# A change to a kernel

A Trainium2 kernel in raw Bass. Each change is traced through the code before it is run; then its result is given, and at the end why.

## The inputs

From the reference program:

~~~python
D_MODEL = 1024
BATCH = 1
SEQ = 512
DEPTH = 2
GRID_W = 64
CTX_LEN = 256
MIX_WIDTH = D_MODEL
RET_WIDTH = MIX_WIDTH // 2
RET_HEADS = 8
RET_HEAD_DIM = RET_WIDTH // RET_HEADS
FOURIER_WIDTH = MIX_WIDTH // 4
FOURIER_GROUPS = 4
CONV_WIDTH = MIX_WIDTH // 4
CONV_GROUPS = 4
CHUNK = 128
ROPE_BASE = 10000.0
FFN_HIDDEN = ((8 * D_MODEL // 3 + 127) // 128) * 128
EPS = 1e-6
Q0 = 0
K0 = Q0 + RET_WIDTH
V0 = K0 + RET_WIDTH
G0 = V0 + RET_WIDTH
F0 = G0 + RET_WIDTH
CB0 = F0 + FOURIER_WIDTH
CC0 = CB0 + CONV_WIDTH
CH0 = CC0 + CONV_WIDTH
IN_WIDTH = CH0 + CONV_WIDTH
kernel_name = 'hybrid_retention_fourier_shortconv_dit'
_drawn_inputs = setup_inputs
def setup_inputs(seed: int = 0) -> dict:
    key = jax.random.key(seed)
    ks = jax.random.split(key, 14)
    f32 = jnp.float32
    def nrm(k, shape, scale):
        return jax.random.normal(k, shape, f32) * scale
    base = np.log(2.0 ** (5.0 + np.arange(RET_HEADS)) - 1.0).astype(np.float32)
    return {
        'x': nrm(ks[0], (BATCH, SEQ, D_MODEL), 1.0),
        'c': nrm(ks[1], (BATCH, D_MODEL), 1.0),
        'ctx': nrm(ks[2], (BATCH, CTX_LEN, D_MODEL), 1.0),
        'c_ctx': nrm(ks[3], (D_MODEL,), 1.0),
        'w_mod': nrm(ks[4], (DEPTH, D_MODEL, 6 * D_MODEL), D_MODEL ** -0.5),
        'b_mod': nrm(ks[5], (DEPTH, 6 * D_MODEL), 0.02),
        'w_in': nrm(ks[6], (DEPTH, D_MODEL, IN_WIDTH), D_MODEL ** -0.5),
        'ret_decay_logit': jnp.asarray(base) + nrm(ks[7], (DEPTH, 2, RET_HEADS), 0.1),
        'mix_conv_w': nrm(ks[8], (DEPTH, 3, CONV_WIDTH), 3 ** -0.5),
        'w_out': nrm(ks[9], (DEPTH, MIX_WIDTH, D_MODEL), MIX_WIDTH ** -0.5),
        'ffn_w_up': nrm(ks[10], (DEPTH, D_MODEL, 2 * FFN_HIDDEN), D_MODEL ** -0.5),
        'ffn_conv_w': nrm(ks[11], (DEPTH, 3, 2 * FFN_HIDDEN), 3 ** -0.5),
        'ffn_w_down': nrm(ks[12], (DEPTH, FFN_HIDDEN, D_MODEL), FFN_HIDDEN ** -0.5),
        'final_norm_g': 1.0 + nrm(ks[13], (D_MODEL,), 0.05),
    }
def setup_inputs(seed=0):
    import zlib
    import numpy as np
    out = dict(_drawn_inputs(seed))
    spreads = {}
    factors = {}
    for name, (base, spread) in spreads.items():
        noise = np.random.default_rng([zlib.crc32(name.encode()), seed]).standard_normal(out[name].shape)
        drawn = base * np.exp(spread * noise) if base else spread * noise
        out[name] = __import__('jax').numpy.asarray(drawn.astype(out[name].dtype))
    for name, factor in factors.items():
        out[name] = (out[name] * factor).astype(out[name].dtype)
    return out
~~~

## The kernel

This version passes the check below. Parts that the changes do not touch are left out, as marked.

~~~python
import concourse.bass as bass
from concourse import mybir
from concourse.alu_op_type import AluOpType as ALU
import numpy as np
P = 128
T, C = 512, 256
TC = T + C
D = 1024
KB = D // P
DEPTH = 2
H, HD = 8, 64
HB = H * HD // P
CH = 128
# ... lines 14 to 22 left out
GRID_W = 64
# ... lines 24 to 26 left out
CG = 32
# ... lines 28 to 68 left out
NORMS = ["n2_0", "n1_1", "n2_1", "final"]
def group_tokens(a, b):
    return (b - a) // (P // CG)
def norm_parts(name):
    return [(0, 0, T), (1, T, TC)] if name in NORMS[:2] else [(0, 0, C), (0, C, T)]
# ... lines 74 to 77 left out
NT = 5
# ... lines 79 to 92 left out
MODS_AT.update({PLAN[0, "down", g] + j: n for g, pair in ((0, (2, 1)), (1, (2, 1)), (2, (2, 1)))
                for j in range(KB - 2 * (g == 2)) for n in (pair[j % 2],)})
# ... lines 95 to 97 left out
MIXER_LEAD = KB
MIXER_TAIL = 4
STATE_SHARE = 2
# ... lines 101 to 103 left out
def retention_plan(l):
    c0, c1 = NLC, NLC + 1
    items = [("state", (c0, None, 4), (c1, None, 4)), ("state", (c1, 4, 0), (c0, 4, 3))]
    if l == 0:
        items += [("chunk", c0, T, slice(HD, P), 4), ("chunk", c1, T + CH, slice(0, HD), 4)]
    pairs = [("state", (c, c, c + 1), (NLC - 1 - c, NLC - 1 - c, NLC - 2 - c)) for c in range(NLC - 1)]
    chunk = [("chunk", c, c * CH, slice(0, P), c) for c in range(NLC)]
# ... lines 111 to 113 left out
def query_directions(rows):
    return [d for d in range(2) if rows.start <= HD * d < rows.stop]
def mixer_plan(l):
# ... lines 117 to 119 left out
    for item in order:
# ... lines 121 to 128 left out
        steps.append([("roots",) + item[1:]])
# ... lines 130 to 132 left out
    spread, shares = len(tiles) - MIXER_LEAD - MIXER_TAIL, [STATE_SHARE if s[0][0] == "state" else 1 for s in steps]
    for n, step in enumerate(steps):
        upto = MIXER_LEAD + spread * sum(shares[:n + 1]) // sum(shares)
# ... lines 136 to 139 left out
def build_program(nc, io):
# ... lines 141 to 149 left out
    x = new("x", [P, KB, TC])
    h_hi = new("h_hi", [P, KB, TC], f32r)
    h_lo = new("h_lo", [P, KB, TC], f32r)
# ... lines 153 to 161 left out
    ident, small = ident_small[:, 0:P], ident_small[:, P:P + 12]
    head_sum, head_row = ident_small[:, P + 12:P + 12 + CG], ident_small[:, P + 44:P + 172]
# ... lines 164 to 169 left out
    vec_w = {"bmod": n_mod, "ffnw": DEPTH * 2 * NHB * 3, "mixw": DEPTH * FB * 3, "fng": KB, "logit": DEPTH * 24}
# ... lines 171 to 180 left out
    roots = new("roots", [P, 2, CH])
    both_roots = roots[:, :, :].rearrange("p a b -> p (a b)")
    ct = new("ct", [P, TC])
    work = top[0]
    assert work + 92160 <= nc.sbuf_usable_end, (work + 92160, nc.sbuf_usable_end)
    Y = at("Y", [P, KB, TC], work)
    kT = at("kT", [P, HB, TC], work + 24576)
    ktok = at("ktok", [P, NLC + NCC, 4 * P], work + 36864)
    vtok = at("vtok", [P, NLC + NCC, 4 * P], work + 49152)
    z = at("z", [P, FB, TC], work + 61440)
# ... lines 191 to 203 left out
    sg = [at(f"sg{i}", [P, TC], work + 61440 + 3072 * i) for i in range(2)]
    hid_hi = at("hid_hi", [P, max(GROUPS), TC], work, f32r)
    hid_lo = at("hid_lo", [P, max(GROUPS), TC], work + 24576, f32r)
    tv = at("tv", [P, TC], work + 49152)
    tg = at("tg", [P, TC], work + 52224)
    expo = at("expo", [P, 6, CH], work + 55296)
    sq = [at(f"sq{i}", [P, TC], work + 61440 + 3072 * i) for i in range(2)]
    nt = [at(f"nt{i}", [P, TC], work + 83968 + 3072 * i) for i in range(2)]
    nt_ring = nt + [tv, tg, at("nt4", [P, TC], work + 24576 + 3072 * (KB - 1))]
    fin = at("fin", [P, KB, T], work)
    sq_sum = at("sq_sum", [P, TC], work + 58368)
    sq_ring = [sq_sum, sq[0], sq[1], nt[0]]
    start_slot = [at(f"start_slot{i}", [P, KB, 2 * P], work + 8192 * i) for i in range(START_SLOTS)]
    start_rows = [at(f"start_rows{i}", [P, 2 * P], work + 49152 + 1024 * i) for i in range(2)]
    c_cols = at("c_cols", [P, KB, CG], work + 51200)
    pair = [nc.alloc_psum_tensor(f"pair{i}", [P, 1024], fp32) for i in range(2)]
    aux_all = nc.alloc_psum_tensor("aux", [P, 2048], fp32)
    aux01, aux23 = aux_all[:, 0:1024], aux_all[:, 1024:2048]
# ... lines 222 to 227 stand in the diff
    def vz(n, d):
        return vz_early[2 * n + d] if n < VALUES_EARLY else vz_late[d]
    V_ORDER = [0, 1, 4, 5, 2, 3]
    def key_bank(c):
        return aux((c + 2) % 4)
    def in_halves(p, ncol):
        return pair[p][:, :].rearrange("p (i c) -> p i c", i=2)[:, :, 0:HALF] if ncol == TC else pair[p][:, 0:ncol]
    def halves(ap, ncol):
        return ap.rearrange("p (i c) -> p i c", i=2) if ncol == TC else ap
    def pieces(a, b, ncol):
        if ncol < TC:
# ... lines 239 to 244 left out
    def vec(name, i):
        return vecs[:, vec_at[name] + i:vec_at[name] + i + 1]
    def vec_dyn(name, i):
        return vecs[:, bass.ds(i + vec_at[name], 1)]
    def mod(l, st, kind, b):
        i = mod_col(l, kind, b)
        return modv[:, st, i:i + 1]
# ... lines 252 to 267 left out
    out_ready, out_stored = sem("out_ready"), sem("out_stored")
# ... lines 269 to 271 left out
    S = []
# ... lines 273 to 279 left out
    norms = {n: {k: sem(f"{k}_{n}") for k in ("sq_ready", "sq_added", "nt_ready", "hi_ready", "h_ready")
                 + (("sums_done", "rs_ready", "rinv_ready", "rbc_ready", "odd_sq_ready", "sq_summed")
# ... lines 282 to 284 left out
    for k in ("sums_done", "rs_ready", "rinv_ready", "rbc_ready"):
# ... lines 286 to 288 left out
    def layer_cols(l):
        return [(0, 0, T), (1, T, TC)] if l == 0 else [(0, 0, T)]
# ... lines 291 to 294 left out
    with block:
        @block.sync
        def _(sp):
# ... lines 298 to 329 left out
            for s in range(2, 3 * HB + 2):
                sp.wait_ge(split, 4 * (s - 1))
                load_slab(s, s % 2)
                if s == 2:
                    for i, name in enumerate(("c", "c_ctx")):
                        sp.dma_start(c_b[:, i, :], io[name].to_broadcast([P, D])).then_inc(c_loaded, 16)
# ... lines 336 to 388 left out
            for part, (_, a, b) in enumerate(norm_parts("final")):
                for k in range(KB):
                    sp.wait_ge(out_ready, KB * part + k + 1)
                    sp.dma_start(io["out"][k, :, a:b], fin[:, k, a:b]).then_inc(out_stored, 16)
            sp.wait_ge(out_stored, 16 * 2 * KB)
        @block.gpsimd
        def _(pool):
# ... lines 396 to 398 left out
            def split_half(s, half):
# ... lines 400 to 409 left out
                nc.gpsimd.tensor_scalar(w_hi[p][:, a:b], raw[p][:, a:b], 1.0, 1.0, ALU.mult, ALU.mult).then_inc(split, 1)
# ... lines 411 to 413 left out
            def lows(name):
                for part, (_, a, b) in enumerate(norm_parts(name)):
                    for k in POOL_LOWS[part]:
                        n = KB * part + k
                        pool.wait_ge(norms[name]["hi_ready"], n + 1)
                        nc.gpsimd.tensor_tensor(h_lo[:, k, a:b], nt_ring[n % NT][:, a:b], h_hi[:, k, a:b].bitcast(fp32),
# ... lines 420 to 427 left out
        def _(act):
# ... lines 429 to 435 left out
            def decays(l):
# ... lines 437 to 445 left out
                for d in range(2):
# ... lines 447 to 450 left out
                    nc.scalar.activation(zeta[:, d, :], ld[:, o + 8 * d:o + 8 * d + 8], ACT.Exp,
                                         scale=small[:, 2 + d:3 + d]).then_inc(s["decay_exp"], 1)
                for d in range(2):
                    r = slice(HD * d, HD * d + HD)
                    nc.scalar.activation(cdec[r, :], ld[r, o + 8 * d:o + 8 * d + 8], ACT.Exp, scale=float(CH))\
                        .then_inc(s["decay_exp"], 1)
            def move_start_rows(b):
# ... lines 458 to 460 left out
                nc.scalar.activation(start_rows[b % 2][:, :], aux(0)[:, 0:2 * P], ACT.Copy).then_inc(start_rows_ready, 1)
            def norm(name, ncol, l, sh, x_ready):
                s = norms[name]
                nc.scalar.activation(root_probe[:, :], eps[:, :], ACT.Sqrt)
# ... lines 465 to 470 left out
                w = group_tokens(0, ncol)
                nc.scalar.activation(both_roots[:, 0:w], aux(2)[:, 0:w], ACT.Sqrt, bias=eps[:, 0:1], scale=1.0 / D)\
                    .then_inc(s["rs_ready"], 1)
                move_start_rows(0)
                if sh is None:
                    return
                cols = [(0, 0, T)] + ([(1, T, TC)] if ncol == TC else [])
                for k in range(KB):
                    for st, a, b in cols:
                        act.wait_ge(s["nt_ready"], len(cols) * k + st + 1)
                        nc.scalar.activation(h_hi[:, k, a:b], nt[k % 2][:, a:b], ACT.Identity,
                                             bias=mod(l, st, sh, k)).then_inc(s["hi_ready"], 1)
# ... lines 483 to 486 left out
            def norm_in_parts(name, first, sh, x_ready):
                s, l, at_ = norms[name], 0 if name == "n2_0" else 1, 2 * NORMS.index(name)
                (_, _, mid), (_, _, ncol) = parts = norm_parts(name)
                def square(k, a, b):
                    if k >= 3:
                        act.wait_ge(s["sq_added"], k - 2)
                    nc.scalar.activation((sq[k % 2] if k else sq_sum)[:, a:b], x[:, k, a:b], ACT.Square)\
                        .then_inc(s["sq_ready"], 1)
                def root(part):
                    w = group_tokens(*parts[part][1:])
                    act.wait_ge(s["sums_done"], at_ + part + 1)
                    nc.scalar.activation(roots[:, part, 0:w], aux(3)[:, part * P:part * P + w], ACT.Sqrt,
                                         bias=eps[:, 0:1], scale=1.0 / D).then_inc(s["rs_ready"], 1)
                def high(part, k):
                    st, a, b = parts[part]
                    n = KB * part + k
                    act.wait_ge(s["nt_ready"], n + 1)
                    made = nt_ring[n % NT][:, a:b]
                    if k in POOL_LOWS[part]:
                        nc.scalar.activation(made, made, ACT.Identity, bias=mod(l, st, sh, k)).then_inc(shifted, 1)
                        act.wait_ge(shifted, pool_lows_before(name, part, k) + 1)
                        nc.scalar.activation(h_hi[:, k, a:b], made, ACT.Copy).then_inc(s["hi_ready"], 1)
                        return
                    nc.scalar.activation(h_hi[:, k, a:b], made, ACT.Identity, bias=mod(l, st, sh, k))\
                        .then_inc(s["hi_ready"], 1)
                for k in range(KB - 2):
                    x_ready(k)
                    if k == 0:
                        nc.scalar.activation(root_probe[:, :], eps[:, :], ACT.Sqrt)
                    square(k, 0, ncol)
                for k in (KB - 2, KB - 1):
                    act.wait_ge(part_added, at_ + k - (KB - 3))
# ... lines 519 to 522 left out
                if sh is not None:
# ... lines 524 to 527 left out
                if sh is None:
# ... lines 529 to 536 left out
            def x_after(first_slab, ctx):
                def ready(k):
                    act.wait_ge(*drained_by(first_slab + k))
                    if ctx is not None:
                        act.wait_ge(ctx[0], ctx[1] + k + 1)
                return ready
            for l in range(DEPTH):
# ... lines 544 to 546 left out
                if l == 0:
                    norm("n1_0", TC, 0, SH1, lambda k: act.wait_ge(x_loaded[k // 2], 16))
                else:
                    norm_in_parts("n1_1", PLAN[0, "down", 2], SH1, x_after(PLAN[0, "down", 2], (S[0]["x2_ctx"], 2 * KB)))
                def copy_out(slab, dst, ncol):
# ... lines 552 to 554 left out
                    nc.scalar.activation(dst if by_stream else halves(dst, ncol),
                                         pair[p][:, 0:ncol] if by_stream else in_halves(p, ncol), ACT.Copy)\
# ... lines 557 to 578 left out
                for j in range(HB):
                    copy_out(k_slab(l, j), kT[:, j, :], TC)
# ... lines 581 to 607 left out
                for step in mixer_plan(l):
# ... lines 609 to 620 left out
                    elif step[0] == "out":
                        col = step[2]
                        act.wait_ge(s["o_done"], n + 1)
                        nc.scalar.activation(Y[:, 0:HB, col:col + CH], by_block(aux(2)), ACT.Copy)\
                            .then_inc(s["o_copied"], 1)
                        nc.scalar.activation(osq[:, :, :], by_block(aux(2)), ACT.Square).then_inc(s["osq_ready"], 1)
                    elif step[0] == "sums":
                        act.wait_ge(s["hsum_done"], n + 1)
                        nc.scalar.activation(roots[:, 0, :], aux(3)[:, 0:CH], ACT.Sqrt, bias=eps[:, 0:1], scale=1.0 / HD)\
                            .then_inc(s["hrs_ready"], 1)
                        n += 1
                if l == 0:
                    act.wait_ge(s["o_ready"], n)
                    for i, name in enumerate(("c", "c_ctx")):
                        act.dma_start(c_b[:, i, :], io[name].to_broadcast([P, D])).then_inc(c_loaded, 16)
# ... lines 636 to 646 left out
                for n in range(dft_slabs(l)):
                    act.wait_ge(s["G_done"], n + 1)
                    nc.scalar.activation(G_hi[:, n, :], aux(n % 2), ACT.Copy).then_inc(s["G_hi_ready"], 1)
# ... lines 650 to 661 left out
                for g, n in enumerate(GROUPS):
                    s0 = PLAN[l, "up", g]
                    def hidden(i, first):
                        by_stream = l == 0 and first
                        def made(p):
                            return pair[p][:, 0:nlat] if by_stream else in_halves(p, nlat)
# ... lines 668 to 687 left out
            norm_in_parts("final", PLAN[1, "down", 2], None, x_after(PLAN[1, "down", 2], None))
        @block.vector
        def _(dve):
            steps = [0]
            def chain(ins, base=None):
                steps[0] += 1
                ins.then_inc(dve_chain, 1)
                dve.wait_ge(dve_chain, steps[0] if base is None else base + steps[0])
            def mod_dots(slab, col, acc, used, scratch=aux01):
                for st in range(2):
                    chain(nc.vector.tensor_tensor_reduce(out=scratch[:, :], in0=slab, in1=c_b[:, st, :], scale=1.0,
                                                         scalar=0.0, op0=ALU.mult, op1=ALU.add,
                                                         accum_out=mod_acc[:, acc, st:st + 1]), mod_dots.base)
                nc.vector.tensor_tensor(modv[:, :, bass.ds(col, 1)], mod_acc[:, acc, :].unsqueeze(2),
                                        vec_dyn("bmod", col).unsqueeze(1).to_broadcast([P, 2, 1]), ALU.add)\
# ... lines 703 to 712 left out
            def log_decays():
                lg = vecs[:, vec_at["logit"]:vec_at["logit"] + DEPTH * 24]
                ya, yb, yc = ldt[:, 0, :], ldt[:, 1, :], ldt[:, 2, :]
                chain(nc.vector.tensor_scalar(yb, lg, -1.0, None, ALU.mult))
# ... lines 717 to 720 left out
                chain(nc.vector.tensor_tensor(ya, ya, yb, ALU.mult))
                chain(nc.vector.tensor_tensor(yb, ya, ya, ALU.mult))
                chain(nc.vector.tensor_scalar(yc, yb, 1.0 / 17, None, ALU.mult))
                for k in range(15, 1, -2):
                    chain(nc.vector.scalar_tensor_tensor(yc, yc, 1.0 / k, yb, ALU.add, ALU.mult))
                chain(nc.vector.scalar_tensor_tensor(yc, yc, 1.0, ya, ALU.add, ALU.mult))
                chain(nc.vector.tensor_scalar(yb, lg, 0.0, None, ALU.min))
                nc.vector.scalar_tensor_tensor(ld[:, :], yc, -2.0, yb, ALU.mult, ALU.add).then_inc(ld_ready, 1)
            def decays(l):
                s = S[l]
                dve.wait_ge(s["decay_exp"], 28)
                for p in range(2):
                    chain(nc.vector.tensor_tensor(mask[:, p, :, :], mask[:, p, :, :],
                                                  expo[:, 1:2, :].to_broadcast([P, 4, CH]), ALU.mult))
                    chain(nc.vector.tensor_tensor(eb[:, p, :, :], eb[:, p, :, :],
                                                  expo[:, 3:4, :].to_broadcast([P, 4, CH]), ALU.mult))
                    chain(nc.vector.tensor_tensor(mask[:, p, :, :], mask[:, p, :, :], eb[:, p, :, :], ALU.add))
                nc.vector.tensor_scalar(zeta[:, :, :], zeta[:, :, :], HD ** -0.5, None, ALU.mult)\
                    .then_inc(s["decay_ready"], 1)
                dve.wait_ge(s["decay_ready"], 1)
            def add_square(name, ncol, p, k):
                s = norms[name]
                dve.wait_ge(s["sq_ready"], k + 1)
                if type(k) is not int or k > 1:
# ... lines 745 to 747 left out
            def norm(name, ncol, l, sc, sh):
                s = norms[name]
                cols = [(0, 0, T)] + ([(1, T, TC)] if ncol == TC else [])
                for k in range(1, KB, 2):
# ... lines 752 to 754 left out
                    nc.vector.tensor_tensor(sq_ring[k % 4][:, 0:ncol], x[:, k, 0:ncol], x[:, k, 0:ncol], ALU.mult)\
                        .then_inc(s["odd_sq_ready"], 1)
                dve.wait_ge(s["rs_ready"], 1)
                at_ = 0
                for _, a, b in cols:
                    w = group_tokens(a, b)
                    nc.vector.reciprocal(both_roots[:, at_:at_ + w], both_roots[:, at_:at_ + w]).then_inc(s["rinv_ready"], 1)
                    at_ += w
                if name == "n1_0":
                    dve.wait_ge(first_loaded, 16 * 2)
                def first_mods(b):
                    dve.wait_ge(start_turned, b + 1)
                    for kind, one in ((0, 1.0), (1, 0.0)):
                        i = kind * KB + b
                        nc.vector.scalar_tensor_tensor(
                            modv[:, :, i:i + 1], aux(1)[:, 4 * b + 2 * kind:4 * b + 2 * kind + 2].unsqueeze(2), one,
                            vecs[:, vec_at["bmod"] + i:vec_at["bmod"] + i + 1].unsqueeze(1).to_broadcast([P, 2, 1]),
                            ALU.add, ALU.add).then_inc(start_ready, 1)
                    dve.wait_ge(start_ready, 2 * b + 2)
                def scale(k):
                    if name == "n1_0":
                        first_mods(k)
# ... lines 777 to 789 stand in the diff
                        nc.vector.scalar_tensor_tensor(h_lo[:, k, a:b], nt[k % 2][:, a:b], mod(l, st, sh, k),
                                                       h_hi[:, k, a:b].bitcast(fp32), ALU.add, ALU.subtract)\
                            .then_inc(s["h_ready"], 1)
                for k in range(KB):
                    if k > 1:
                        dve.wait_ge(s["h_ready"], len(cols) * (k - 1))
                    scale(k)
                    low(k)
            def norm_in_parts(name, first, kind, sc, sh, mods=None, mods_in=None):
                s, at_ = norms[name], 2 * NORMS.index(name)
# ... lines 800 to 803 left out
                def update(k, part, ins_sem):
                    st, a, b = parts[part]
                    nc.vector.scalar_tensor_tensor(x[:, k, a:b], pair[k % 2][:, a:b], mod(lx, st, kind, k), x[:, k, a:b],
                                                   ALU.mult, ALU.add).then_inc(ins_sem, 1)
# ... lines 808 to 813 left out
                def invert(part):
                    w = group_tokens(*parts[part][1:])
                    dve.wait_ge(s["rs_ready"], at_ + part + 1)
                    nc.vector.reciprocal(roots[:, part, 0:w], roots[:, part, 0:w]).then_inc(s["rinv_ready"], 1)
                def scale(part, k):
                    st, a, b = parts[part]
                    if k == 0:
                        dve.wait_ge(s["rbc_ready"], at_ + part + 1)
# ... lines 822 to 829 stand in the diff
                    nc.vector.scalar_tensor_tensor(h_lo[:, k, a:b], nt_ring[(KB * part + k) % NT][:, a:b], mod(l, st, sh, k),
                                                   h_hi[:, k, a:b].bitcast(fp32), ALU.add, ALU.subtract)\
                        .then_inc(s["h_ready"], 1)
                def finish(part, k):
# ... lines 834 to 841 stand in the diff
                        mod_dots(mod_slot[k % 2][:, :], MOD_START + mods + k, k % 2, mod_used)
                    if k == KB - 2:
                        add_square(name, ncol, (k - 1) % 2, k - 1)
                    dve.wait_ge(part_done, at_ + k - (KB - 3))
                    update(k, 0, part_added)
                add_part(KB - 2, 0, KB - 1)
                if mods_in is not None:
                    mods_in()
# ... lines 850 to 853 left out
                if sc is None:
# ... lines 855 to 860 left out
                if sc is None:
# ... lines 862 to 870 left out
                for k in (3, None, 4, 5, None, 6, None, 7):
                    if k is None:
# ... lines 873 to 886 left out
            for l in range(DEPTH):
# ... lines 888 to 890 left out
                if l == 0:
                    norm("n1_0", TC, 0, SC1, SH1)
                def rope(buf, unit):
                    p = unit % 2
                    dve.wait_ge(rot_loaded[p], 64 * (l * HB + unit // 2 + 1))
                    chain(nc.vector.tensor_tensor(rot[p][:, :], rot[p][:, :], rope_sin[:, :], ALU.mult))
                    chain(nc.vector.tensor_tensor(buf, buf, rope_cos[:, :], ALU.mult))
# ... lines 898 to 921 left out
                def convolution(b):
                    w = [vec("mixw", (l * FB + b) * 3 + t) for t in range(3)]
# ... lines 924 to 926 left out
                    chain(nc.vector.tensor_scalar(ct[:, 0:nlat], z[:, b, 0:nlat], w[1], None, ALU.mult))
                    for _, a0, a1 in cols:
                        chain(nc.vector.scalar_tensor_tensor(ct[:, a0 + 1:a1], z[:, b, a0:a1 - 1], w[0],
                                                             ct[:, a0 + 1:a1], ALU.mult, ALU.add))
                        chain(nc.vector.scalar_tensor_tensor(ct[:, a0:a1 - 1], z[:, b, a0 + 1:a1], w[2],
                                                             ct[:, a0:a1 - 1], ALU.mult, ALU.add))
                    dve.wait_ge(*drained_by(PLAN[l, "cbf"] + 2 * b))
                    nc.vector.tensor_tensor(Y[:, 6 + b, 0:nlat], Y[:, 6 + b, 0:nlat], ct[:, 0:nlat], ALU.mult)\
# ... lines 935 to 944 left out
                def scaled_values(n):
                    for d in range(2):
                        nc.vector.tensor_tensor(vz(n, d)[:, :, :],
                                                vtok[:, pairs[n][1 + d][0], :].rearrange("p (h e) -> p h e", h=H),
                                                zeta[:, d, :].unsqueeze(2).to_broadcast([P, H, HD]), ALU.mult)\
                            .then_inc(s["vz_ready"], 1)
                def decayed(n):
                    for d, (_, prev, to) in enumerate(pairs[n][1:]):
                        r = slice(HD * d, HD * d + HD)
                        chain(nc.vector.tensor_tensor(state[r, to, :, :], state[r, prev, :, :],
                                                      cdec[r, :].unsqueeze(2).to_broadcast([HD, H, HD]), ALU.mult))
                chunks = [item for item in retention_plan(l) if item[0] == "chunk"]
                def decayed_queries(n):
                    _, _, col, rows, _ = chunks[n]
                    for d in query_directions(rows):
                        for hh in range(2):
                            to, r = slice(HD * d, HD * d + HD), slice(HD * hh, HD * hh + HD)
                            nc.vector.tensor_tensor(qxi[to, hh, :, :], Y[r, 0:HB, col:col + CH], xi[r, d, :, :], ALU.mult)\
# ... lines 963 to 977 left out
                for item in mixer_plan(l):
                    if item[0] == "tile":
                        _, phase, j, k = item
                        if k == KB - 1 and phase == "cch" and j % 2:
# ... lines 982 to 984 left out
                            nc.vector.tensor_tensor(halves(z[:, b, 0:nlat], nlat), in_halves(1, nlat), halves(z[:, b, 0:nlat], nlat),
                                                    ALU.mult)\
# ... lines 987 to 996 left out
                    if item[0] == "state":
                        n_state += 1
                        dve.wait_ge(s["u_done"], n_state)
                        U = aux(3).rearrange("p (h e) -> p h e", h=H)
# ... lines 1001 to 1018 left out
                    name, c, col, rows, slot = item
# ... lines 1020 to 1032 left out
                    elif name == "sums":
                        dve.wait_ge(s["hrs_ready"], n_chunk + 1)
                        nc.vector.reciprocal(roots[:, 1, :], roots[:, 0, :]).then_inc(s["hrinv_ready"], 1)
                    elif name == "roots":
                        dve.wait_ge(s["hbc_done"], n_chunk + 1)
                        dve.wait_ge(s["o_copied"], n_chunk + 1)
                        nc.vector.tensor_tensor(q, one_of_each, q, ALU.mult).then_inc(s["o_ready"], 1)
# ... lines 1040 to 1072 left out
                for b in range(FB):
                    nc.vector.scalar_tensor_tensor(
                        Y[:, 4 + b, 0:T].rearrange("p (t s) -> p t s", s=2),
                        small[:, 4:6].unsqueeze(1).to_broadcast([P, T // 2, 2]), mid[:, b:b + 1],
                        aux(2 + b).rearrange("p (t s) -> p t s", s=2), ALU.mult, ALU.add).then_inc(s["four_ready"], 1)
# ... lines 1078 to 1084 left out
                def residual(first, kind, ctx_ready, ctx_before=0, m=None, counts=None, name=None):
# ... lines 1086 to 1090 left out
                    def two_blocks(i):
                        for p in range(2):
                            if counts:
                                at_ = 2 * i + p
# ... lines 1095 to 1098 left out
                            for st, a0, a1 in reversed(cols):
# ... lines 1100 to 1103 left out
                                ins.then_inc(drained[p] if st == 0 else ctx_ready, 1)
# ... lines 1105 to 1125 left out
                for g, n in enumerate(GROUPS):
                    s0 = PLAN[l, "up", g]
                    def hidden_block(i, base, by_stream):
# ... lines 1129 to 1151 left out
                        nc.vector.tensor_tensor(tv[:, 0:nlat], tv[:, 0:nlat], tg[:, 0:nlat], ALU.mult)\
# ... lines 1153 to 1169 left out
                    residual(PLAN[l, "down", g], G2, s.get("x2_ctx"), g * KB if l == 0 else 0, m, counts,
                             None if g < len(GROUPS) - 1 else "final" if l else "n1_1")
# ... lines 1172 to 1180 left out
                else:
                    norm_in_parts("final", PLAN[1, "down", 2], G2, None, None)
        @block.tensor
        def _(pe):
            def products(out, cols, w, x_hi, x_lo, first, last, lo_ready):
                wh, wl = w
                for k, (wt, xt) in enumerate(((wh, x_hi), (wl, x_hi), (wh, x_lo))):
                    if k == 2 and lo_ready is not None:
# ... lines 1189 to 1194 left out
            def begin(p, s, uses):
                pe.wait_ge(split, 4 * s + 2)
                if uses is not None:
                    pe.wait_ge(drained[p], uses)
            def tile(p, s, n, order, hi, lo, cols, ready):
# ... lines 1200 to 1202 left out
                hi_ready, lo_ready = ready(n) if ready is not None else (None, None)
                if hi_ready is not None:
                    pe.wait_ge(*hi_ready)
                t = slice(n * P, n * P + P)
                ins = products(pair[p], cols, (w_hi[p][:, t], w_lo[p][:, t]), hi[:, k, :], lo[:, k, :],
# ... lines 1208 to 1221 left out
            def high_weights_first(s, order, hi, lo, cols, ready):
                pe.wait_ge(split, 4 * s + 1)
                pe.wait_ge(drained[0], pair_uses(s))
                for kind, blocks in ((0, range(4)), (2, range(2)), (1, range(4)), (2, range(2, 4))):
                    if kind == 1:
                        pe.wait_ge(split, 4 * s + 2)
                    for n in blocks:
# ... lines 1229 to 1231 left out
                        for a, b in cols:
                            place = BANK if a == HALF else a
                            ins = nc.tensor.matmul(pair[0][:, place:place + b - a], wt[0][:, n * P:n * P + P],
# ... lines 1235 to 1246 left out
            def start_mods(b):
# ... lines 1248 to 1250 left out
                for k in range(KB):
                    g = k % 4 * CG
                    ins = nc.tensor.matmul(aux(0)[g:g + CG, 0:2 * P], c_cols[:, k, :], start_slot[start_place(b)][:, k, :],
                                           start=k < 4, stop=k >= 4)
                ins.then_inc(start_used, 1)
            def keep_busy(n):
                for _ in range(n):
                    nc.tensor.matmul(pair[0][:, 0:2 * P], x[:, 0, 0:P], x[:, 1, 0:2 * P], start=True, stop=True)
            def turn_mods(b):
# ... lines 1260 to 1262 left out
                for kind in range(2):
                    ins = nc.tensor.matmul(aux(1)[:, 4 * b + 2 * kind:4 * b + 2 * kind + 2],
                                           start_rows[b % 2][:, kind * P:kind * P + P], small[:, 6:8], start=True, stop=True)
# ... lines 1266 to 1271 left out
            def sum_squares(name, k):
                s, at_ = norms[name], 0
                pe.wait_ge(s["odd_sq_ready"] if k % 2 else s["sq_ready"], k // 2 + 1)
                for st, a, b in layer_cols(0):
                    w = group_tokens(a, b)
                    for g in range(P // CG):
                        ins = nc.tensor.matmul(aux(2)[g * CG:g * CG + CG, at_:at_ + w], ones[:, 0:1].to_broadcast([P, CG]),
                                               sq_ring[k % 4][:, a + g * w:a + g * w + w], start=k == 0 and st == 0,
                                               stop=k == KB - 1, skip_group_check=True)
                    at_ += w
                ins.then_inc(s["sq_summed"] if k < KB - 1 else s["sums_done"], 1)
            def part_tile(p, s, n, order, hi, lo, name, part, ready, halves_=(0, 1, 2)):
# ... lines 1284 to 1288 left out
                hi_ready, lo_ready = ready(part, n) if ready is not None else (None, None)
                if hi_ready is not None and 0 in halves_:
                    pe.wait_ge(*hi_ready)
                w = slice(n * P, n * P + P)
                for j in halves_:
                    wt, xt = ((w_hi, hi), (w_lo, hi), (w_hi, lo))[j]
                    if j == 2 and lo_ready is not None:
                        pe.wait_ge(*lo_ready)
                    ins = nc.tensor.matmul(pair[p][:, a:b], wt[p][:, w], xt[:, k, a:b], start=opens and j == 0,
# ... lines 1298 to 1301 left out
                    elif n == len(order) - 1:
                        ins.then_inc(done, 1)
                return ins
            def part_sums(name, part):
                s = norms[name]
                _, a, b = norm_parts(name)[part]
                for i, (buf, wait) in enumerate(((sq_sum, (s["sq_added"], KB - 2 + part)),
                                                 (sq[1], (s["sq_ready"], KB + 2 * part)))):
                    pe.wait_ge(*wait)
                    w = group_tokens(a, b)
                    for g in range(P // CG):
                        ins = nc.tensor.matmul(aux(3)[g * CG:g * CG + CG, part * P:part * P + w],
# ... lines 1314 to 1330 stand in the diff
                slabs(first + 2, KB // 2 - 2, *rest)
                s0, at_ = first + KB - 2, 2 * NORMS.index(name)
                one = (order, hi, lo, name)
                for p in range(2):
                    begin(p, s0 + p, pair_uses(s0))
                    for n in range(len(order)):
                        ins = part_tile(p, s0 + p, n, *one, 0, None)
                    ins.then_inc(part_done, 1)
                for p in range(2):
                    pe.wait_ge(part_added, at_ + p + 1)
# ... lines 1341 to 1348 left out
                if name == "final":
# ... lines 1350 to 1367 left out
                    if n >= LOW_LAG:
                        p, k = turns[n - LOW_LAG]
                        part_tile(p, first + p, k, *one, 0, ready, (2,))
                for p, k in in_turns(KB, KB):
                    part_tile(p, first + p, k, *one, 1, ready)
            def spread_roots(name, ncol):
                s = norms[name]
                at_ = 0
# ... lines 1376 to 1382 stand in the diff
            for l in range(DEPTH):
                s = S[l]
                both, lat = [(0, HALF), (HALF, TC)], [(0, T)]
                cols = both if l == 0 else lat
                n1, n2 = norms[f"n1_{l}"], norms[f"n2_{l}"]
                if l == 0:
                    pe.wait_ge(x_loaded[0], 16)
# ... lines 1390 to 1399 left out
                    spread_roots("n1_0", TC)
# ... lines 1401 to 1422 left out
                def values(j):
                    slab_ = v_slab(l, j)
                    pe.wait_ge(split, 4 * slab_ + 2)
                    if j == 0:
                        pe.wait_ge(*drained_by(k_slab(l, 1)))
                        pe.wait_ge(n1["nt_ready"], 2 * KB)
                    for half in range(2):
                        if half:
                            pe.wait_ge(split, 4 * slab_ + 4)
                        k, w = 2 * j + half, slice(half * 4 * P, (half + 1) * 4 * P)
                        for c in range(NLC + NCC):
                            t = slice(c * P, c * P + P)
# ... lines 1435 to 1462 left out
                def channels(n):
                    if n >= 2:
                        pe.wait_ge(s["G_split"], n - 1)
                    bank = aux(n % 2)
# ... lines 1467 to 1483 left out
                for item in mixer_plan(l):
# ... lines 1485 to 1491 left out
                    if item[0] == "state":
# ... lines 1493 to 1497 left out
                        for hd in range(H):
                            for d in range(2):
                                ins = nc.tensor.matmul(aux(3)[HD * d:HD * d + HD, hd * HD:hd * HD + HD],
# ... lines 1501 to 1512 left out
                    name, c, col, rows, slot = item
                    if name == "scores":
# ... lines 1515 to 1521 left out
                        for b in range(HB):
                            for hh in range(2):
                                r = slice(HD * hh, HD * hh + HD)
                                ins = nc.tensor.matmul(aux(hh)[:, b * CH:b * CH + CH], kT[r, b, col:col + CH],
                                                       Y[r, b, col:col + CH], start=True, stop=True)
                        ins.then_inc(s["scores_done"], 1)
                    elif name == "out":
                        n_queries += 2 * len(query_directions(rows))
# ... lines 1530 to 1535 left out
                        for b in range(HB):
                            for hh in range(2):
                                nc.tensor.matmul(aux(2)[HD * hh:HD * hh + HD, b * CH:b * CH + CH],
                                                 state[rows, slot, 2 * b + hh, :], qxi[rows, hh, b, :],
                                                 start=b == 0, stop=True, skip_group_check=b > 0)
                        for b in range(HB):
                            for hh in range(2):
                                r = slice(HD * hh, HD * hh + HD)
                                ins = nc.tensor.matmul(aux(2)[r, b * CH:b * CH + CH],
# ... lines 1545 to 1615 left out
def tables():
# ... lines 1617 to 1619 left out
    rows = T // GRID_W
# ... lines 1621 to 1645 left out
    both = np.concatenate([np.cos(th), -np.sin(th)], axis=1) / np.sqrt(n)
# ... lines 1647 to 1655 left out
def kernel(x, c, ctx, c_ctx, w_mod, b_mod, w_in, ret_decay_logit, mix_conv_w, w_out, ffn_w_up, ffn_conv_w,
# ... lines 1657 to 1692 left out
    fng = np.asarray(final_norm_g).reshape(KB, P).T
# ... lines 1694 to 1715 left out
~~~

## The check

Each version is built for the chip and then run in the instruction-level simulator with its race detector on. The run must end, and the outputs must be finite and agree with the reference within bounds. A version can fail by a data race, a semaphore race, a deadlock, NaN or inf, wrong values, a read of memory that it has not written, or a refusal by the build. The simulator fills memory that was never written with NaN and refuses most reads of bytes that still belong to an earlier tile.

## Change 1, to the kernel above

~~~diff
--- before.py
+++ after.py
@@ -222,6 +222,10 @@
     one_of_each = aux_all[:, :].rearrange("p (b i) -> p b i", b=4)[:, :, 0:CH]
     def aux(i):
         return aux_all[:, i * 512:i * 512 + 512]
+    def spread_place(part, w):
+        return aux_all[:, :].rearrange("p (b i) -> p b i", b=4)[:, :, (2 + part) * P:(2 + part) * P + w]
+    def by_group(ap):
+        return ap.rearrange("p (g w) -> p g w", g=P // CG)
     middle = pair[0][:, 1022:1024]
     def v_bank(c):
         return pair[1][:, c * 4 * P:(c + 1) * 4 * P] if c < 2 else aux(c - 2)
@@ -777,13 +781,9 @@
                     for st, a, b in cols:
                         if k == 0:
                             dve.wait_ge(s["rbc_ready"], st + 1)
-                        nc.vector.scalar_tensor_tensor(nt[k % 2][:, a:b], aux23[:, a:b], mod(l, st, sc, k),
-                                                       x[:, k, a:b], ALU.mult, ALU.mult).then_inc(s["nt_ready"], 1)
-                if sc is None:
-                    for k in range(KB):
-                        nc.vector.scalar_tensor_tensor(fin[:, k, :], aux23[:, 0:T], vec("fng", k), x[:, k, 0:T],
-                                                       ALU.mult, ALU.mult).then_inc(out_ready, 1)
-                    return
+                        nc.vector.scalar_tensor_tensor(by_group(nt[k % 2][:, a:b]), spread_place(st, group_tokens(a, b)),
+                                                       mod(l, st, sc, k), by_group(x[:, k, a:b]), ALU.mult, ALU.mult)\
+                            .then_inc(s["nt_ready"], 1)
                 def low(k):
                     for st, a, b in cols:
                         dve.wait_ge(s["hi_ready"], len(cols) * k + st + 1)
@@ -822,8 +822,9 @@
                     n = KB * part + k
                     if n >= NT:
                         dve.wait_ge(*low_ready(norms, pool_low, name, (n - NT) // KB, (n - NT) % KB))
-                    nc.vector.scalar_tensor_tensor(nt_ring[n % NT][:, a:b], aux(2 + part)[:, 0:b - a], mod(l, st, sc, k),
-                                                   x[:, k, a:b], ALU.mult, ALU.mult).then_inc(s["nt_ready"], 1)
+                    nc.vector.scalar_tensor_tensor(by_group(nt_ring[n % NT][:, a:b]), spread_place(part, group_tokens(a, b)),
+                                                   mod(l, st, sc, k), by_group(x[:, k, a:b]), ALU.mult, ALU.mult)\
+                        .then_inc(s["nt_ready"], 1)
                 def low(part, k):
                     st, a, b = parts[part]
                     dve.wait_ge(s["hi_ready"], KB * part + k + 1)
@@ -834,8 +835,9 @@
                     _, a, b = parts[part]
                     if k == 0:
                         dve.wait_ge(s["rbc_ready"], at_ + part + 1)
-                    nc.vector.scalar_tensor_tensor(fin[:, k, a:b], aux(2 + part)[:, 0:b - a], vec("fng", k), x[:, k, a:b],
-                                                   ALU.mult, ALU.mult).then_inc(out_ready, 1)
+                    nc.vector.scalar_tensor_tensor(by_group(fin[:, k, a:b]), spread_place(part, group_tokens(a, b)),
+                                                   vec("fng", k), by_group(x[:, k, a:b]), ALU.mult, ALU.mult)\
+                        .then_inc(out_ready, 1)
                 for k in (KB - 2, KB - 1):
                     if mods is not None:
                         dve.wait_ge(mod_loaded[k % 2], 16 * ((mods + k) // 2 + 1))
@@ -1314,17 +1316,18 @@
                                                ones[:, 0:1].to_broadcast([P, CG]),
                                                buf[:, a + g * w:a + g * w + w], start=i == 0, stop=i == 1)
                 ins.then_inc(s["sums_done"], 1)
-            def spread(out, rows, w):
+            def spread(part, rows, w):
                 for g in range(P // CG):
-                    ins = nc.tensor.matmul(out[:, g * w:g * w + w], small[:, 8 + g:9 + g].to_broadcast([P, P]),
-                                           rows, start=True, stop=True)
+                    r = slice(g * CG, g * CG + CG)
+                    ins = nc.tensor.matmul(spread_place(part, w)[:, g, :], small[r, 6:7].to_broadcast([CG, P]), rows[r],
+                                           start=True, stop=True)
                 return ins
             def part_roots(name, part):
                 s = norms[name]
                 _, a, b = norm_parts(name)[part]
                 pe.wait_ge(s["rinv_ready"], 2 * NORMS.index(name) + part + 1)
                 w = group_tokens(a, b)
-                spread(aux(2 + part), roots[:, part, 0:w], w).then_inc(s["rbc_ready"], 1)
+                spread(part, roots[:, part, 0:w], w).then_inc(s["rbc_ready"], 1)
             def slabs_into_norm(first, order, hi, lo, cols, ready, name, free, turns=None):
                 rest = (order, hi, lo, cols, ready)
                 first_pair(first, *rest, turns or last_late(len(order), 5 if name in NORMS[:2] else 4), turns is not None)
@@ -1376,7 +1379,7 @@
                 for part, (_, a, b) in enumerate(layer_cols(0)):
                     w = group_tokens(a, b)
                     pe.wait_ge(s["rinv_ready"], part + 1)
-                    spread(aux(2 + part), both_roots[:, at_:at_ + w], w).then_inc(s["rbc_ready"], 1)
+                    spread(part, both_roots[:, at_:at_ + w], w).then_inc(s["rbc_ready"], 1)
                     at_ += w
             pe.wait_ge(fills, 2)
             all_k = list(range(KB))
~~~

### Trace

1. The diff, hunk by hunk.
- Hunk 1 adds `spread_place(part, w)`, a view of `aux_all` as [P, 4 banks, 512] cut to columns `(2 + part) * P` up to `+ w` of every bank. It also adds `by_group`, which splits a free range into 4 groups.
- Hunk 2, DVE `norm.scale`: reads `spread_place(st, ...)` instead of `aux23[:, a:b]`, with 3-D operands. It removes the `if sc is None` block.
- Hunk 3, DVE `norm_in_parts.scale`: reads `spread_place(part, ...)` instead of `aux(2 + part)`.
- Hunk 4, `finish`: the same move, output `fin`, semaphore `out_ready`.
- Hunk 5, PE `spread`: group g now writes bank g, contracts over 32 partitions `r`, and uses `small[r, 6:7]` instead of `small[:, 8 + g:9 + g]`. `part_roots` passes `part`.
- Hunk 6: `spread_roots` passes `part`.

2. Shapes and bounds. `group_tokens` is (b − a) // 4: 128 for T, 64 for C.
- Part 0 covers columns 256..383 (w = 128) or 256..319 (w = 64) of each bank.
- Part 1 covers columns 384..447. For "n2_1" and "final" both parts are 256 tokens, so w = 64.
- Everything stays below 512. `by_group` gives [P, 4, w], which matches `spread_place`.
- Each DVE instruction still takes one tensor input from PSUM and writes SBUF. The shapes agree.

3. The removed block. `norm` on DVE is called only as `norm("n1_0", TC, 0, SC1, SH1)`, so `sc is None` never held. The block holds no wait. The 16 `out_ready` increments come from `finish`, 2 parts × 8. No count changes.

4. Operand legality of the new matmul.
- `small[r, 6:7].to_broadcast([CG, P])` and `rows[r]` both start at partitions 0, 32, 64, 96 for g = 0..3. The output starts at partition 0 and has 128 partitions.
- The Trainium skill, "TensorE: Matmul & The Clock Gate", states that the row tile follows the start partition of both operands, at 0/32/64/96. All four positions are legal.
- Four row tiles can run at once, and those that do must not write the same PSUM bank × quadrant. Here g = 0..3 write banks 0..3, one each.
- Across two `spread` calls, the same g returns to the same bank from the same row tile.
- The lines that fill `small` column 6 are left out. The result is right if that column has a single one per 32 partitions. The printed code uses `small[:, 6:8]` only as the row picker in `turn_mods`.

5. New bank users in `n1_0`. Before the change, `spread_roots` put part 0 in bank 2 and part 1 in bank 3. Banks 0 and 1 belonged to the start mods:
- `start_mods` writes `aux(0)[.., 0:256]`.
- ACT `move_start_rows` reads `aux(0)[:, 0:2 * P]`.
- `turn_mods` writes `aux(1)[:, 4b..4b+4]`, columns 0..31.
- DVE `first_mods` reads `aux(1)`.

Now `spread` writes all four banks and `scale` reads all four. The columns are disjoint from the start mods (256 upward, against 0..255 and 0..31). The question is whether the banks are used at the same time. The Trainium skill, "PSUM — Partial Sum Buffer", states that two engines on one bank × quadrant collide even at disjoint columns, read against read included.

6. Part 0 read against part 1 write, run by hand.
- DVE issues reciprocal 0 (`rinv_ready` = 1) and reciprocal 1 (= 2), then `first_mods(0)`, then `scale(0)`.
- PE waits `rinv_ready >= 1`, spreads part 0 (`rbc_ready` = 1), waits `rinv_ready >= 2`, and spreads part 1 (`rbc_ready` = 2).
- DVE at k = 0, st = 0 has `dve.wait_ge(s["rbc_ready"], st + 1)`, which is 1. It then reads columns 256..383 of banks 0..3 on all 128 partitions.
- PE's part 1 matmuls write columns 384..447 of the same banks, held back only by `rinv_ready >= 2`, which was met earlier.
- One other wait could close this: `dve.wait_ge(start_turned, 1)` in `first_mods(0)`. It would close it only if `turn_mods(0)` follows `spread_roots` on PE. That order lies in left-out lines.
- In the old code the pair was bank 2 against bank 3 and needed no order.

7. ACT `move_start_rows(0)` against PE `spread`.
- ACT does the Sqrt with `.then_inc(s["rs_ready"], 1)` and then `move_start_rows(0)`, which reads bank 0.
- `rs_ready` releases the DVE reciprocal, `rinv_ready` releases PE, and g = 0 writes bank 0, all quadrants.
- The copy comes after the increment, so this chain does not cover it.
- `spread_roots` waits only on `rinv_ready`.
- PE is ordered behind the copy if `turn_mods(0)`, which consumes `start_rows`, precedes `spread_roots`. In that order the closing wait of step 6 is lost.
- So with `start_mods(0)` in front of `spread_roots` and `start_mods(1)` behind it, either place of `turn_mods(0)` leaves one of the two pairs unordered: step 6 if `turn_mods(0)` comes first, step 7 if it comes after.

8. Later trips of the `n1_0` loop.
- `scale(k)` calls `first_mods(k)`, which waits `start_turned >= k + 1`, for k = 0..7. The start mods are therefore pipelined with `scale`.
- At k = 0, after `first_mods(0)` has raised `start_ready` to 2, DVE reads banks 0 and 1 twice through `spread_place`.
- `start_ready` is raised to 2 before those reads, so a PE wait for 2 on it cannot cover them.
- The waits of `turn_mods(1)`, `start_mods` and `move_start_rows(1)` are left out. The diff leaves them unchanged, and it adds no PE or ACT wait on `nt_ready`.
- The same holds at k = 3 against block 4 and at k = 6 against block 7. At k = 7 no start block remains.
- These are further same-bank pairs with no printed order.

9. `norm_in_parts`.
- `part_sums` for part 1 writes `aux(3)[.., 128:128 + w]`, and ACT `root(1)` reads it.
- `scale(0, k)` formerly read bank 2 only. It now reads bank 3 after only `rbc_ready >= at_ + 1`.
- `part_roots(name, 1)` writes all four banks after `rinv_ready >= at_ + 2`. Whether DVE places `invert(1)` after all part 0 scales is left out. Part 0 has 8 scales against a ring of NT = 5.
- `mod_dots` uses `scratch=aux01`, which is 1024 columns, so it covers columns 256..447 of banks 0 and 1. A call between `spread` and the last `scale` would overwrite roots. The printed calls stand in the `KB - 2, KB - 1` loop before the scales, and other calls are left out.
- These come later than steps 6 to 8.

10. Written-bits. Every `spread` matmul has `start=True`, which clears the bits of its whole bank. `start_mods` accumulates in bank 0 (`start=k < 4`), but its eight matmuls are consecutive on PE, so no `spread` falls inside the group. `sum_squares` has finished before `rs_ready`. Data in other columns survives the clearing.

11. Weighing.
- The build should accept the operands (steps 2 and 4). No semaphore count changes, so no deadlock or semaphore race is added.
- The diff makes banks 0..3 common to `spread`, `scale`, the start mods and the part sums, and it adds no wait.
- The first fault falls in `n1_0`. It is either ACT's read of bank 0 against the spread write, or DVE's part 0 read against the part 1 spread. Step 8 adds more pairs.
- Wrong values from column 6 or from the scratch are only possible and rank lower.
- The forecast is a PSUM bank conflict reported as a data race.

Verdict before the run: it fails with a data race (chance of passing: 10 in 100).

### Result

The version failed with a data race.

~~~text
PsumBankConflict: PSUM bank conflict (core 0): DVE READ(aux) and the earlier PE WRITE(aux) both use PSUM bank 5, partitions 0-31, and nothing orders them: the earlier instruction is PE instruction #87 and engine DVE is only synchronized with PE instructions through #81.
Prior Instruction I-6221 :  PE Matmult out=[dt.float32@aux_set+896:[[2048, 128], [1, 64]]] in=[dt.float32@roots_75_set+8320:[[256, 32], [1, 64]], dt.float32@ident_small_63_set+9734:[[300, 32], [0, 128]]] start_tensor_calc=True stop_tensor_calc=True tile_size=(32, 128) tile_position=(32, 0) 
Current Instruction I-3574 : DVE TensorScalarPtr wait:S[start_mods_turned]>=1 out=[dt.float32@modv_67_set:[[192, 128], [96, 2]]] in=[dt.float32@aux_set+512:[[2048, 128], [1, 2]], 1, dt.float32@vecs_69_set:[[428, 128], [0, 2], [1, 1]]] op0=AluOpType.add reverse0=False op1=AluOpType.add reverse1=False apply_transpose=False is_tensor_scalar_addr=False is_scalar_tensor_tensor=True is_tensor_tensor_scan=False negate_second_output=False  update:S[start_mods_ready]++1
~~~

## Why change 1 failed

Another version passed the same check. Against the failing version (the hunks that bear on the fault; 4 others are left out):

~~~diff
--- before.py
+++ after.py
@@ -781,9 +785,8 @@
                     for st, a, b in cols:
                         if k == 0:
                             dve.wait_ge(s["rbc_ready"], st + 1)
-                        nc.vector.scalar_tensor_tensor(by_group(nt[k % 2][:, a:b]), spread_place(st, group_tokens(a, b)),
-                                                       mod(l, st, sc, k), by_group(x[:, k, a:b]), ALU.mult, ALU.mult)\
-                            .then_inc(s["nt_ready"], 1)
+                        nc.vector.scalar_tensor_tensor(nt[k % 2][:, a:b], aux23[:, a:b], mod(l, st, sc, k),
+                                                       x[:, k, a:b], ALU.mult, ALU.mult).then_inc(s["nt_ready"], 1)
                 def low(k):
                     for st, a, b in cols:
                         dve.wait_ge(s["hi_ready"], len(cols) * k + st + 1)
@@ -1312,22 +1314,26 @@
                     pe.wait_ge(*wait)
                     w = group_tokens(a, b)
                     for g in range(P // CG):
-                        ins = nc.tensor.matmul(aux(3)[g * CG:g * CG + CG, part * P:part * P + w],
+                        ins = nc.tensor.matmul(part_sum(part, slice(g * CG, g * CG + CG), w),
                                                ones[:, 0:1].to_broadcast([P, CG]),
                                                buf[:, a + g * w:a + g * w + w], start=i == 0, stop=i == 1)
                 ins.then_inc(s["sums_done"], 1)
-            def spread(part, rows, w):
+            def spread(out, rows, w):
+                for g in range(P // CG):
+                    ins = nc.tensor.matmul(out[:, g * w:g * w + w], small[:, 8 + g:9 + g].to_broadcast([P, P]),
+                                           rows, start=True, stop=True)
+                return ins
+            def spread_by_rows(banks, rows, w):
                 for g in range(P // CG):
                     r = slice(g * CG, g * CG + CG)
-                    ins = nc.tensor.matmul(spread_place(part, w)[:, g, :], small[r, 6:7].to_broadcast([CG, P]), rows[r],
-                                           start=True, stop=True)
+                    ins = nc.tensor.matmul(banks[:, g, 0:w], small[r, 6:7].to_broadcast([CG, P]), rows[r], start=True, stop=True)
                 return ins
             def part_roots(name, part):
                 s = norms[name]
                 _, a, b = norm_parts(name)[part]
                 pe.wait_ge(s["rinv_ready"], 2 * NORMS.index(name) + part + 1)
                 w = group_tokens(a, b)
-                spread(part, roots[:, part, 0:w], w).then_inc(s["rbc_ready"], 1)
+                spread_by_rows(spread_banks(name, part), roots[:, part, 0:w], w).then_inc(s["rbc_ready"], 1)
             def slabs_into_norm(first, order, hi, lo, cols, ready, name, free, turns=None):
                 rest = (order, hi, lo, cols, ready)
                 first_pair(first, *rest, turns or last_late(len(order), 5 if name in NORMS[:2] else 4), turns is not None)
@@ -1379,7 +1385,7 @@
                 for part, (_, a, b) in enumerate(layer_cols(0)):
                     w = group_tokens(a, b)
                     pe.wait_ge(s["rinv_ready"], part + 1)
-                    spread(part, both_roots[:, at_:at_ + w], w).then_inc(s["rbc_ready"], 1)
+                    spread(aux(2 + part), both_roots[:, at_:at_ + w], w).then_inc(s["rbc_ready"], 1)
                     at_ += w
             pe.wait_ge(fills, 2)
             all_k = list(range(KB))
~~~

The message pairs a `spread` matmul of part 1 in `n1_0` with DVE's read in `first_mods(0)`. The output offset 896 is 512 + 384: `aux(1)`, column `(2 + 1) * P`, width 64, g = 1, `tile_position=(32, 0)`. The read is `aux(1)[:, 0:2]` at offset 512. The two `pair` tensors likely hold banks 0 to 3, which makes `aux(1)` bank 5.

The read carries only the wait `start_turned >= 1`, raised by `turn_mods(0)` (likely #81). PE then issues four part 0 matmuls and g = 0, 1 of part 1, reaching #87. The wait on `rbc_ready` comes only after `first_mods(k)` in `scale`, so nothing orders the pair.

The deciding rule is in the Trainium skill, "PSUM — Partial Sum Buffer": two engines on one bank × quadrant collide even at disjoint columns. The message applies the same rule. In the passing kernel `spread_roots` wrote only `aux(2)` and `aux(3)`, so the choice of bank protected `first_mods`.

The repair restores `spread(aux(2 + part), ...)` and the `aux23[:, a:b]` read for `n1_0`, which removes the shared bank and cures the fault. On a chip, an overlap would raise `PSUM_COLLISION` and can return wrong read data, by that page; not run.

The trace in hindsight. The cause was partly found. Step 5 decided it: `spread` now writes `aux(1)`, which `first_mods` reads, and disjoint columns still collide. Steps 6 to 8 followed other pairs, and step 11's "either ACT's read of bank 0 ... or DVE's part 0 read" is false: the first fault reported is the `first_mods(0)` read of `aux(1)`. The message indicates that `turn_mods(0)` precedes `spread_roots`, so step 6's pair was also open; the restored banks remove it. Steps 4, 6, 7, 8 and 9 rested on left-out lines. The passing version keeps `small[r, 6:7]`, which settles step 4's doubt in the simulator. It places the part sums and part spreads through `part_sum` and `spread_banks`, whose definitions are left out, so step 9's bank 3 pair stays unsettled.

To carry over. When a change spreads a matmul output over more PSUM banks, list every other engine's access to each newly used bank, disjoint columns included. For each one that comes after the new matmuls, check that the wait in front of it covers them, not only an earlier PE instruction; for each one that comes before, check that a PE wait in front of the matmuls covers it.
